# A change to a kernel

A Trainium2 kernel in Tile. Each change is traced through the code before it is run; then its result is given, and at the end why.

## The inputs

From the reference program:

~~~python
D_MODEL = 1024
BATCH = 1
SEQ = 1024
DEPTH = 1
DEC_BATCH = 8
DEC_SEQ = 1
PAST_LEN = 256
PAGE_SIZE = 128
N_HEADS = 16
HEAD_DIM = 64
KV_HEADS = 4
Q_PER_KV = N_HEADS // KV_HEADS
ATTN_SCALE = HEAD_DIM ** -0.5
IDX_HEADS = 8
IDX_DIM = 64
IDX_SCALE = IDX_DIM ** -0.5
IDX_W_SCALE = IDX_HEADS ** -0.5
TOPK_MAX = 256
QBLK = 128
D_SGU = D_MODEL
SGU_GROUPS = 8
SGU_CH = D_SGU // SGU_GROUPS
CHUNK = 128
D_FF = 4 * D_MODEL
PLE_DIM = 256
EPS = 1e-6
IN_SPLITS = (N_HEADS * HEAD_DIM, KV_HEADS * HEAD_DIM, KV_HEADS * HEAD_DIM,
             IDX_HEADS * IDX_DIM, IDX_DIM, IDX_HEADS, D_SGU, D_SGU, D_MODEL, D_MODEL)
IN_WIDTH = sum(IN_SPLITS)
kernel_name = "dsa_gmlp_gated_hybrid_step"
_first_inputs = setup_inputs
_narrow_inputs = setup_inputs
~~~

The reference program's inputs, by name, type and shape:

~~~text
x_prompt: float32 [1, 1024, 1024]
x_sample: float32 [8, 1, 1024]
cache_k: float32 [1, 20, 128, 4, 64]
cache_v: float32 [1, 20, 128, 4, 64]
cache_kidx: float32 [1, 20, 128, 64]
page_table: int32 [8, 2]
p_prompt: float32 [1, 1, 1024, 256]
p_sample: float32 [1, 8, 1, 256]
g_mix: float32 [1, 1024]
w_in: float32 [1, 1024, 6216]
g_q: float32 [1, 64]
g_k: float32 [1, 64]
g_sgu: float32 [1, 1024]
w_s: float32 [1, 8, 128, 128]
b_s: float32 [1, 8, 128]
w_o: float32 [1, 1024, 1024]
g_ffn: float32 [1, 1024]
w_up: float32 [1, 1024, 4096]
w_down: float32 [1, 4096, 1024]
g_ple: float32 [1, 1024]
w_pg: float32 [1, 1024, 1024]
w_p: float32 [1, 256, 1024]
~~~

## The kernel

This version passes the check below. Parts that the changes do not touch are left out, as marked.

~~~python
from contextlib import ExitStack
import concourse.bass as bass
import concourse.tile as tile
from concourse import mybir
from concourse._compat import with_exitstack
from concourse.masks import make_identity
F32 = mybir.dt.float32
F32R = mybir.dt.float32r
I32 = mybir.dt.int32
AF = mybir.ActivationFunctionType
ALU = mybir.AluOpType
PSUM = bass.MemoryType.PSUM
DRAM = bass.MemoryType.DRAM
P = 128
D = 1024
S = 1024
NB = 8
T = S + NB
G = T // 3
KC = D // P
NT = S // P
HQ = 16
HKV = 4
HD = 64
HI = 8
PAST = 256
NPG = 2
LD = PAST + 1
TOPK = 256
TOPK_D = 64
FFB = 8
TH = T // 2
TQ = T // 4
# ... lines 34 to 39 stand in the diff
LEAD = 3
AHEAD = {"q": -800.0, "k": -800.0, "v": -800.0, "ga": -800.0, "vb": -800.0, "u": -1500.0}
GROUP_NS = 3530.0
TAKEN = -3.2e38
FUTURE = -3.0e38
BETWEEN = -3.1e38
HIDE = -1e30
GROUPS = [(0, G), (G, 2 * G), (2 * G, 3 * G)]
LATE = [(TOPK, TOPK + (T - TOPK) // 2), (TOPK + (T - TOPK) // 2, T)]
class Counted:
    def __init__(self, eng, count):
        self._eng, self._count = eng, count
    def __getattr__(self, name):
        fn = getattr(self._eng, name)
        def call(*args, **kw):
            self._count(name, args, kw)
            return fn(*args, **kw)
        return call
@with_exitstack
def step_kernel(ctx, tc, xT, pT, w_in, w_o, w_up, w_down, w_pg, w_p, gv, gqk, wsT, b_s,
                cache_k, cache_v, cache_ki, pages, yT, kT, kiT, v_nat, vn_nat, vnsT):
    nc = tc.nc
    act, pool, sp = nc.scalar, nc.gpsimd, nc.sync
    clock = {"pe": 0.0, "dve": 0.0, "pump": False}
    def columns(ap):
        n = 1
        for d in ap.shape[1:]:
            n *= d
        return n
    def count_pe(name, args, kw):
        if name == "transpose":
            clock["pe"] += 108.0
        else:
            n = columns(args[2])
            clock["pe"] += n / 2.4 + 3.0 if args[2].dtype == F32R else max(n / 0.6, 215.0)
    def count_dve(name, args, kw):
        out = kw.get("in_values") if name == "match_replace" else kw.get("in_") if name == "max" else None
        if out is None:
            out = kw["out"] if "out" in kw else args[0]
        if not clock["pump"]:
            clock["dve"] = max(clock["dve"], clock["pe"])
        clock["dve"] += 1.05 * columns(out) + 70.0
    pe, dve = Counted(nc.tensor, count_pe), Counted(nc.vector, count_dve)
    cst = ctx.enter_context(tc.tile_pool(name="cst", bufs=1))
    big = ctx.enter_context(tc.tile_pool(name="slots", bufs=1))
    sml = ctx.enter_context(tc.tile_pool(name="small", bufs=1))
    ps = ctx.enter_context(tc.tile_pool(name="ps", bufs=1, space=PSUM))
    drm = ctx.enter_context(tc.tile_pool(name="drm", bufs=1, space=DRAM))
    ctx.enter_context(tc.manual_schedule())
    def slot(name, shape=(P, T), dt=F32):
        return big.tile(list(shape), dt, name=name, tag="s", bufs=NSLOT)
    def part(name):
        return big.tile([P, G], F32, name=name, tag="part", bufs=3)
    def wide(name, dt=F32):
        return big.tile([P, KC, T], dt, name=name, tag="wide", bufs=1)
    def small(name, shape, dt=F32, bufs=1):
        return sml.tile(list(shape), dt, name=name, tag=name, bufs=bufs)
    def bank(name):
        return ps.tile([P, 512], F32, name=name, tag="mm", bufs=4)
    def bank2(name):
        return ps.tile([P, 1024], F32, name=name, tag="big", bufs=2)
    mm = pe.matmul
    deferred = []
    background = []
    def later(n, fn):
        deferred.append([n, fn])
    def pump(ahead):
        clock["pump"] = True
        while background and clock["dve"] < clock["pe"] + GROUP_NS + ahead:
            try:
                if next(background[0]) is None:
                    break
            except StopIteration:
                background.pop(0)
        clock["pump"] = False
    paced = []
    tiny = []
    def drip():
        if tiny:
            tiny.pop(0)()
    def tick(ahead=None):
        for gen in list(paced):
            if next(gen, None) is None:
                paced.remove(gen)
        due = []
        for d in deferred:
            d[0] -= 1
            if d[0] <= 0:
                due.append(d)
        for d in due:
            deferred.remove(d)
            d[1]()
        while tiny:
            drip()
        if ahead is not None:
            pump(ahead)
    def flush():
        while deferred or tiny:
# ... lines 138 to 144 stand in the diff
    pauses = (w_in.shape[0], at_pg)
    raws, halves = {}, {}
    at = [0]
    def load_weight(n):
        if n < len(plan) and n not in raws:
            src, k, _ = plan[n]
            raws[n] = slot("wraw", [P, k, P])
            sp.dma_start(out=raws[n], in_=src)
    def split_weight(n):
        if n < len(plan) and n not in halves:
            load_weight(n)
            _, k, eng = plan[n]
            hi = slot("whi", [P, k, P], F32R)
            lo = slot("wlo", [P, k, P], F32R)
            act.copy(hi, raws[n])
            eng.tensor_tensor(out=lo, in0=raws[n], in1=hi.bitcast(F32), op=ALU.subtract)
            halves[n] = (hi, lo)
    def weight():
        n = at[0]
        at[0] += 1
        split_weight(n)
        if n + 1 not in pauses:
            split_weight(n + 1)
            if n + 2 not in pauses:
                load_weight(n + 2)
        return halves.pop(n)
    def dense(A, groups=GROUPS, W=None, base=0):
        hi, lo = W or weight()
        n = len(A[0])
        for a, b in groups:
            p = bank("acc")
            for k in range(n):
                for w, x in ((hi, A[0]), (hi, A[1]), (lo, A[0])):
                    mm(p[:, :b - a], w[:, base + k, :], x[k][:, a:b],
                       start=(k == 0 and w is hi and x is A[0]), stop=(k == n - 1 and w is lo))
            yield a, b, p[:, :b - a]
    def dense_in_step(A, jobs, hook=None, lag=0, ks=range(KC)):
        n = len(A[0])
        for step in range(n + lag * (len(jobs) - 1)):
            for j, ((hi, lo), groups, outs) in enumerate(jobs):
                at_ = step - lag * j
                if not 0 <= at_ < n:
                    continue
                k = ks[at_]
                for w, x in ((hi, A[0]), (hi, A[1]), (lo, A[0])):
                    for (a, b), p in zip(groups, outs):
                        mm(p[:, :b - a], w[:, k, :], x[k][:, a:b],
                           start=(at_ == 0 and w is hi and x is A[0]), stop=(at_ == n - 1 and w is lo))
            if hook:
                hook(step)
        return [[(a, b, p[:, :b - a]) for (a, b), p in zip(groups, outs)] for _, groups, outs in jobs]
# ... lines 196 to 200 left out
    def token_sums(sq, sel, then, make, wait):
        p = make("hst")
        for j in range(4):
            mm(p[32 * j:32 * j + 32, :QT], sel, sq[:, 2 * P * j:2 * P * j + QT], start=True, stop=True)
# ... lines 205 to 215 left out
    def inv_rms(sq, n, name, then, make=bank2, wait=later):
        r = small(name, [P, NT + 1])
        pool.memset(r, 1.0)
        def power(prompt, new):
            dve.tensor_scalar(by_pairs(r[:, :NT]), prompt[:, :, :, 0], 1.0 / n, EPS, op0=ALU.mult, op1=ALU.add)
            dve.tensor_scalar(r[:NB, NT:], new[:, 0:1], 1.0 / n, EPS, op0=ALU.mult, op1=ALU.add)
            pool.tensor_tensor(out=r, in0=r, in1=half[:, :NT + 1], op=ALU.pow)
            then(r)
        token_sums(sq, ones, power, make, wait)
# ... lines 225 to 234 left out
    def across(out, col):
        n = col.shape[0]
# ... lines 237 to 239 left out
    x0s = [slot("x0") for _ in range(KC)]
    sp.dma_start(out=raws[0][:, :FIRST], in_=w_in[0][:, :FIRST])
# ... lines 242 to 246 left out
    sp.dma_start(out=raws[0][:, FIRST:], in_=w_in[0][:, FIRST:])
# ... lines 248 to 265 left out
    for _ in range(WARM):
# ... lines 267 to 272 left out
    def square_input(k):
        if k % 2:
            act.activation(x0s[k], x0s[k], AF.Square)
# ... lines 276 to 279 left out
    for k in range(KC):
# ... lines 281 to 283 left out
        xh.append(h)
        xl.append(l)
# ... lines 286 to 294 left out
    for k in range(1, KC):
        dve.tensor_tensor(out=accsq, in0=accsq, in1=x0s[k], op=ALU.add)
# ... lines 297 to 358 left out
    def index_pages():
# ... lines 360 to 364 left out
        dve.tensor_scalar(idx, pf[:, :NB * NPG], float(P), pf[:, NB * NPG:], op0=ALU.mult, op1=ALU.add)
# ... lines 366 to 372 left out
    at[0] = 2
    qb = bank2("acc2")
    both = dense_in_step(X, [(halves.pop(0), GROUPS, [bank("acc") for _ in GROUPS]),
                             (halves.pop(1), LATE, [qb[:, :512], qb[:, 512:]])], lag=LAG)
# ... lines 377 to 381 left out
    paced.append(pages_)
# ... lines 383 to 398 left out
    def score_tiles(tiles):
        behind = None
        n = 0
        for i in tiles:
            L = (i + 1) * P
            mask[i] = m = mask_tile(i)
            for h in range(HI):
# ... lines 406 to 414 left out
                def behind(m=m, rl=rl, h=h, i=i, L=L):
                    if h == 0:
                        dve.tensor_scalar(m, rl, wi[:, i, h:h + 1], None, op0=ALU.mult)
                    else:
                        dve.scalar_tensor_tensor(out=m, in0=rl, scalar=wi[:, i, h:h + 1], in1=m,
                                                 op0=ALU.mult, op1=ALU.add)
                    if h == HI - 1:
                        pool.affine_select(out=m[:, L - P:], in_=m[:, L - P:], pattern=[[-1, P]],
                                           compare_op=ALU.is_ge, fill=FUTURE, base=0, channel_multiplier=1)
                        scored.add(i)
# ... lines 425 to 437 left out
    def take_tiles(tiles):
        while not all(i in scored for i in tiles):
            yield None
        for _ in range(TOPK // 8):
# ... lines 442 to 447 left out
        for i in tiles:
            dve.tensor_scalar(mask[i], mask[i], BETWEEN, HIDE, op0=ALU.is_gt, op1=ALU.mult)
            done.add(i)
        yield 1
    paced.append(score_tiles(range(2, NT)))
# ... lines 453 to 459 left out
    def head_scale(sq, f, then=None):
        def sums():
            pool.memset(f, 1.0)
            token_sums(sq, pair, factor, bank, later)
        def factor(prompt, new):
# ... lines 465 to 467 left out
            dve.tensor_scalar(f, f, 1.0 / HD, EPS, op0=ALU.mult, op1=ALU.add)
# ... lines 469 to 473 left out
        later(2, sums)
# ... lines 475 to 477 left out
    def square_heads(c, sq, a, b, p):
        act.activation(sq[:, a:b], p, AF.Square)
        if b == T:
            act.copy(dq[:, c, :], p[:, S - a:])
    for c in range(KC):
        qs, sq = [slot("qs", dt=F32R) for _ in range(2)], slot("sq")
        for a, b, p in dense(X):
            split_heads(qs, a, b, p, lambda: square_heads(c, sq, a, b, p))
# ... lines 486 to 488 left out
        head_scale(sq, s_q[:, c])
    dks = [None, None]
    def key_block(c, kr, sq):
# ... lines 492 to 520 left out
        head_scale(sq, f, spread)
    for c in range(HKV // 2):
        kr, sq = slot("kr"), slot("sq")
        for a, b, p in dense(X):
            act.copy(kr[:, a:b], p)
            act.activation(sq[:, a:b], p, AF.Square)
            tick(AHEAD["k"])
        key_block(c, kr, sq)
    vts = []
    vdec = small("vdec", [NB, HKV * HD])
    def value_block(c, vr):
# ... lines 532 to 535 left out
        vts.append(vt)
# ... lines 537 to 553 left out
    def decode():
        while pages_ in paced:
# ... lines 556 to 581 left out
        while len(paced) > 1 or deferred:
# ... lines 583 to 588 left out
        for b in range(NB + 1):
            if b:
                mm(lg[:NB * HI, :LD], zqi[:, b - 1].rearrange("p a c -> p (a c)"), kbs.pop(b - 1),
# ... lines 592 to 618 left out
        zqs = [slot("zq", [P, NB, NB * HQ]) for _ in range(2)]
# ... lines 620 to 643 left out
        for b in range(NB + 1):
            if b:
                kb = kbs.pop(b - 1)
# ... lines 647 to 663 left out
        dve.tensor_tensor_reduce(out=pr, in0=sd[:, :LD], in1=dm, scale=1.0, scalar=FUTURE, op0=ALU.add,
# ... lines 665 to 690 left out
        for n in range(2):
            for step in range(-1, NPG):
                for j in range(4):
                    b = 4 * n + j
                    rows = slice(b * HQ, (b + 2) * HQ)
                    if step < 0:
                        w, v = pnt[:, rows], vdec
                    else:
                        w, v = ptd[:, step * P:][:, rows], pgs[b - b % 2][:, (b % 2) * 2 + step, :]
                    mm(po[32 * j:32 * j + 32, n * PAST:(n + 1) * PAST], w, v, start=(step < 0),
                       stop=(step == NPG - 1), skip_group_check=True)
# ... lines 702 to 707 left out
        for _ in range(4):
# ... lines 709 to 719 left out
    paced.append(decode())
    project_values()
    for g in range(NT):
# ... lines 723 to 727 left out
        pool.tensor_scalar(sg, sg, 0.5, 0.5, op0=ALU.mult, op1=ALU.add)
# ... lines 729 to 731 left out
    for g in range(NT):
        vb = vba[:, g, :]
        sq = vacc if g == 0 else slot("sq")
        for a, b, p in dense(X):
            dve.tensor_tensor(out=vb[:, a:b], in0=p, in1=R[:, a:b], op=ALU.mult)
            act.activation(vb[:, a:b], vb[:, a:b], AF.Gelu_apprx_tanh)
            act.activation(sq[:, a:b], vb[:, a:b], AF.Square)
            act.activation(vb[:, a:b], vb[:, a:b], AF.Copy, scale=gvt[:, 1, g:g + 1])
            tick(AHEAD["vb"])
        if g:
            pool.tensor_tensor(out=vacc, in0=vacc, in1=sq, op=ALU.add)
# ... lines 743 to 774 left out
    def mix_out(g, vn):
# ... lines 776 to 779 left out
        dve.scalar_tensor_tensor(out=mx[:, :S].rearrange("p (n t) -> p n t", t=P),
                                 in0=p.rearrange("p (n t) -> p n t", t=P), scalar=0.5,
                                 in1=bh[:, g, :].unsqueeze(1).to_broadcast([P, NT, P]),
                                 op0=ALU.mult, op1=ALU.add)
        dve.tensor_scalar(mx[:, S:], vnd[:, g, :], w00[:, g:g + 1], bh[:, g, 0:1], op0=ALU.mult, op1=ALU.add)
# ... lines 785 to 792 left out
    def load_queries(i):
        qsts[i] = [slot("qst", [P, KC, P], F32R) for _ in range(2)]
# ... lines 795 to 804 left out
    def sgu_gate(g, groups=GROUPS, W=None):
        u, mx = us.pop(g), mixed.pop(g)
        for a, b, p in dense(X, groups, W):
# ... lines 808 to 810 left out
            dve.scalar_tensor_tensor(out=mx[:, a:b], in0=sg, scalar=1.0, in1=mx[:, a:b],
                                     op0=ALU.add, op1=ALU.mult)
# ... lines 813 to 833 left out
    while paced:
# ... lines 835 to 845 left out
    class Op:
        def __init__(self, eng, ns, fn, deps=(), prio=0.0, lag=0.0):
# ... lines 848 to 851 left out
            self.end = None
            self.on = None
            ops.append(self)
        def start(self, n, free):
            t = free[self.eng[n]]
            for d in self.deps:
                t = max(t, d.end + d.lag + (LAT if d.on != self.eng[n] else 0.0 if d.on == "PE" else LAT2))
            return t
    def emit():
        free = dict.fromkeys(engines, 0.0)
        todo = list(ops)
        while todo:
            ready = []
            for o in todo:
                if any(d.end is None for d in o.deps):
                    continue
                e, t, n = min((o.start(n, free) + o.ns[n], o.start(n, free), n) for n in range(len(o.eng)))
                ready.append((t, o.prio, len(ready), o, e, n))
            first = min(r[0] for r in ready)
            best = min((r for r in ready if r[0] <= first + SLACK), key=lambda r: (r[1], r[0]) if SLACK else r[:2])
            t, _, _, o, e, n = best
            o.end, o.on = e, o.eng[n]
# ... lines 874 to 878 left out
    for a, b in GROUPS[NG:]:
        rest = {}
        def project(eng, k, a, b, rest):
            if k == 0:
                rest["p"] = bank("acc")
# ... lines 884 to 892 left out
        def times(eng, a, b, rest):
            eng.scalar_tensor_tensor(out=mx_last[:, a:b], in0=rest["sg"], scalar=1.0, in1=mx_last[:, a:b],
                                     op0=ALU.add, op1=ALU.mult)
# ... lines 896 to 906 left out
    for tiles in pairs:
        rounds = [i for i in tiles if i not in done]
        if rounds:
            gen = takers[tiles]
            for _ in range(left(tiles)):
# ... lines 912 to 921 left out
    def unit_ops(n, i, c):
# ... lines 923 to 944 left out
        def masked(eng, h):
# ... lines 946 to 950 left out
            env["p"].append(s)
            eng.tensor_tensor_reduce(out=s, in0=env["sc", h][:, :L], in1=mask[i], scale=1.0, scalar=FUTURE,
                                     op0=ALU.add, op1=ALU.max, accum_out=env["mx"][:, h:h + 1])
# ... lines 954 to 962 left out
        some = 2 if L <= 512 else 1
        for h0 in range(0, 4, some):
# ... lines 965 to 968 left out
            s_ops.append(so)
            for h in hs:
                mo = Op("DVE", 1.06 * L + 60, lambda e, h=h: masked(e, h), [so, back3, taken.get(i)], prio)
                bo = Op("DVE", 75.0, lambda e, h=h: bias(e, h), [mo], prio)
                exps.append(Op("ACT", 1.06 * L + 240, lambda e, h=h: exponential(e, h), [bo], prio))
            s_used.append(mo)
# ... lines 975 to 1007 left out
        for j in range(i + 1):
            to = Op("PE", 430.0, lambda e, j=j: turn(e, j),
                    exps + [t_ops[-1] if t_ops else None, t_used[-2] if len(t_used) >= 2 else None], prio + T_LAST)
            t_ops.append(to)
            ko = Op(("ACT", "DVE"), (500.0, 620.0), lambda e, j=j: keep(e, j),
                    [to, pv_ops[-3] if len(pv_ops) >= 3 else None], prio - 0.5)
            t_used.append(ko)
            pv_ops.append(Op("PE", 460.0, lambda e, j=j: values(e, j),
                             [ko, gt, pv_ops[-1] if pv_ops else None], prio))
        lasts.append(t_ops[-1])
        def merge(eng):
            eng.tensor_tensor(out=env["g2"], in0=env["po"][:, :256].rearrange("p (a t) -> p a t", a=2),
                              in1=env["g2"], op=ALU.mult)
        def add(eng):
            eng.tensor_tensor(out=m[:, 2 * c:2 * c + 2, cols], in0=env["g2"], in1=env["ms"], op=ALU.add)
        mg = Op("DVE", 340.0, merge, [pv_ops[-1]], prio - 0.5)
        ends.append(Op("Pool", 700.0, add, [mg], prio))
    for n, (i, c) in enumerate(units):
        if i not in q_ops:
            query_ops(i, [lasts[n - 4]] if n >= 4 else [], n - 8.0)
        unit_ops(n, i, c)
    def new_rows(eng):
        ga, ms = small("gad", [P, KC, NB]), small("msd", [P, KC, NB])
        sp.dma_start(out=ga, in_=sga_d[:, :, S:])
        sp.dma_start(out=ms, in_=msgu_d[:, :, S:])
        eng.tensor_tensor(out=od, in0=od, in1=ga, op=ALU.mult)
        eng.tensor_tensor(out=m[:, :, S:], in0=od, in1=ms, op=ALU.add)
    new = Op("Pool", 500.0, new_rows, [lasts[2], gated_out], 2.0)
    Op("SP", 60.0, lambda e: load_weight(at[0]), [lasts[-8]], 0.0)
    mh, ml = [None] * KC, [None] * KC
    def m_hi(eng, k):
        mh[k] = slot("mh", dt=F32R)
        eng.copy(mh[k], m[:, k, :])
    def m_lo(eng, k):
        ml[k] = slot("ml", dt=F32R)
        eng.tensor_tensor(out=ml[k], in0=m[:, k, :], in1=mh[k].bitcast(F32), op=ALU.subtract)
    sw = Op("ACT", 950.0, lambda e: split_weight(at[0]), [lasts[-5]], len(units) - 5.0, lag=1000.0)
    for k in range(KC):
        done_ = [e for e, (i, c) in zip(ends, units) if c == k // 2] + [new]
        hi = Op("ACT", 960.0, lambda e, k=k: m_hi(e, k), done_ + [sw], len(units) - 4.0 + k // 2 + 1.5)
        Op("DVE", 1150.0, lambda e, k=k: m_lo(e, k), [hi], len(units) - 4.0 + k // 2 + 1.5)
    emit()
    x1_d = drm.tile([P, KC, T], F32, name="x1_d")
    W0 = weight()
    x1a = wide("x1")
    x1 = [x1a[:, k, :] for k in range(KC)]
    for k in range(KC):
        sp.dma_start(out=x1[k], in_=xT[k])
    def in_step(A, hook=None, W=None, ks=range(KC)):
        return dense_in_step(A, [(W or weight(), GROUPS, [bank("acc") for _ in GROUPS])], hook, ks=ks)[0]
    class Norm:
        def __init__(self, gi, name, x):
            self.gi, self.name, self.x = gi, name, x
# ... lines 1061 to 1074 stand in the diff
        def keep(self, r):
            self.r = r
        def hook(self, k):
            if k == 3:
                inv_rms(self.acc, D, "r_" + self.name, self.keep, wait=lambda n, fn: setattr(self, "turn", fn))
            if k == 4:
                self.turn()
            if k == KC - 1:
                self.R = along_tokens(self.r, "R_" + self.name)
    def by_halves(ap):
        return ap.rearrange("p (s c) -> p s c", s=2)
    class Pair:
        def __init__(self, name, one):
            self.one = one
            if one:
                t = bank2(name)
                self.at = [t[:, 512 * s:512 * s + TQ] for s in range(2)]
                self.all = by_halves(t)[:, :, :TQ]
            else:
                self.at = [bank(name)[:, :TQ] for _ in range(2)]
        def views(self, *aps):
            if self.one:
                return [(self.all, *map(by_halves, aps))]
            return [(self.at[s], *(ap[:, TQ * s:TQ * s + TQ] for ap in aps)) for s in range(2)]
        def to(self, out, first):
            for p, o in self.views(out):
                if first:
                    act.copy(o, p)
                else:
                    dve.tensor_tensor(out=o, in0=p, in1=o, op=ALU.add)
        def plus(self, out, other):
            for p, o, x in self.views(out, other):
                dve.tensor_tensor(out=o, in0=p, in1=x, op=ALU.add)
    xop = {}
    xg = {}
    def scale(k):
        if k == KC - 1:
            xg[k] = slot("xg")
        else:
            xg[k] = x1[k]
        act.activation(xg[k], x1[k], AF.Copy, scale=gvt[:, 2, k:k + 1])
    def quarter(kk, r, c):
        return xg[kk + 4 * r][:, c * TH:c * TH + TH]
    def less(out, x, y):
        dve.tensor_tensor(out=out, in0=x, in1=y, op=ALU.subtract)
    def x_pieces(which):
        for i, kk in which:
            x_sum(i, kk)
        for i, kk in which:
            xop[i, kk] = op = slot("xop", [P, 2, TH], F32R)
            act.copy(op[:, 0], quarter(kk, *AT[i]))
        for i, kk in which:
            less(xop[i, kk][:, 1], quarter(kk, *AT[i]), xop[i, kk][:, 0].bitcast(F32))
    AT = ((0, 0), (0, 0), (1, 0), (1, 1), (0, 1), (1, 1), (1, 0))
    def x_sum(i, kk):
        b11, b12, b21, b22 = (quarter(kk, r, c) if i > 1 or not r else None for r in range(2) for c in range(2))
        if i == 1:
            less(b11, b12, b11)
        elif i == 4:
            less(b12, b22, b12)
        elif i == 5:
            less(b22, b22, b11)
        elif i == 6:
            less(b21, b21, b22)
    wraws, wsum, wop = {}, {}, {}
    USTEPS = [(f, j) for f in range(FFB) for j in range(2)]
    def up_load(n):
        if n < len(USTEPS):
            f, j = USTEPS[n]
            wraws[n] = [slot("uraw", [P, KC, P]) for _ in range(2)]
            for r in range(2):
                sp.dma_start(out=wraws[n][r], in_=w_up[4 * f + j + 2 * r])
    def up_sums(n, last=False):
        if n < len(USTEPS):
            top, low = wraws[n]
            a11, a12, a21, a22 = top[:, :4], top[:, 4:], low[:, :4], low[:, 4:]
            if last:
                pool.tensor_tensor(out=wsum[n][:, :4], in0=a12, in1=wsum[n][:, 4:], op=ALU.subtract)
                return
            wsum[n] = w = slot("us", [P, KC, P])
            pool.tensor_tensor(out=w[:, :4], in0=a21, in1=a22, op=ALU.add)
            pool.tensor_tensor(out=w[:, 4:], in0=w[:, :4], in1=a11, op=ALU.subtract)
            pool.tensor_tensor(out=a21, in0=a11, in1=a21, op=ALU.subtract)
    def up_split(g):
        n, i = divmod(g, 7)
        if n < len(USTEPS):
            top, low = wraws[n]
            s_ = wsum[n]
            src = (top[:, :4], s_[:, :4], top[:, 4:], s_[:, :4], low[:, :4], s_[:, 4:], low[:, 4:])[i]
            wop[g] = op = slot("uop", [P, 2, 4, P], F32R)
            act.copy(op[:, 0], src)
            dve.tensor_tensor(out=op[:, 1], in0=src, in1=op[:, 0].bitcast(F32), op=ALU.subtract)
            if i == 1:
                up_sums(n, True)
    M = (mh, ml)
# ... lines 1170 to 1179 stand in the diff
        for a, b, p in blocks:
            dve.tensor_tensor(out=x1[k][:, a:b], in0=p, in1=x1[k][:, a:b], op=ALU.add)
            for _ in range(2):
                if xq and k > 1:
                    x_pieces([xq.pop(0)])
        sp.dma_start(out=x1_d[:, k, :], in_=x1[k])
# ... lines 1186 to 1191 stand in the diff
            if k - 1 < 4:
                xq += [(0, k - 1), (1, k - 1)]
# ... lines 1194 to 1204 stand in the diff
    h_d = drm.tile([FFB - 1, 4, 2, P, 2, TH], F32, name="h_d")
    hs_d = drm.tile([FFB - 1, 3, P, 2, TH], F32, name="hs_d")
    e_d = drm.tile([P, KC, T], F32, name="e_d")
    hw = x1a
    own_ops = {}
    pieces = []
    def operands(f, j, top, low):
        b11, b12 = top[:, :TH], top[:, TH:]
        b21, b22 = low[:, :TH], low[:, TH:]
        def keep(i, src):
            def piece():
                if f != DOWN[0] and i > 3:
                    sp.dma_start(out=hs_d[f, i - 4, :, j, :], in_=src)
                    return
                op = slot("hop", [P, 2, TH], F32R)
                act.copy(op[:, 0], src)
                less(op[:, 1], src, op[:, 0].bitcast(F32))
                if f == DOWN[0]:
                    own_ops[i, j] = op
                else:
                    sp.dma_start(out=h_d[f, i, :, :, j, :].rearrange("h p t -> p h t"), in_=op.bitcast(F32))
            return piece
        def sub(out, x, y):
            return lambda: less(out, x, y)
        return [keep(0, b11), sub(b11, b12, b11), keep(1, b11), keep(2, b21), keep(3, b22), sub(b12, b22, b12),
                keep(4, b12), sub(b22, b22, b11), keep(5, b22), sub(b21, b21, b22), keep(6, b21)]
    loaded = {}
    def embed_load(g):
        if g not in loaded:
            loaded[g] = [slot("pe") for _ in range(2)], slot("pwraw", [P, 4, 2, P])
            es, raw = loaded[g]
            for k in range(2):
                sp.dma_start(out=es[k], in_=pT[k])
            sp.dma_start(out=raw, in_=w_p[4 * g:4 * g + 4].rearrange("c p k m -> p c k m"))
        return loaded[g]
    def embed(g):
        es, raw = embed_load(g)
        ph, pl = [], []
        for e in es:
            ph.append(slot("ph", dt=F32R))
            act.copy(ph[-1], e)
        hi = slot("pwhi", [P, 4, 2, P], F32R)
        act.copy(hi, raw)
        def low(k):
            l = slot("pl", dt=F32R)
            pl.append(l)
            dve.tensor_tensor(out=l, in0=es[k], in1=ph[k].bitcast(F32), op=ALU.subtract)
        lo = slot("pwlo", [P, 4, 2, P], F32R)
        lows = [lambda: low(0), lambda: low(1),
                lambda: dve.tensor_tensor(out=lo, in0=raw, in1=hi.bitcast(F32), op=ALU.subtract)]
        def project(n):
            e = slot("e")
            for a, b, p in dense((ph, pl), W=(hi[:, n], lo[:, n])):
                act.activation(e[:, a:b], p, AF.Copy, scale=0.5)
                yield
            sp.dma_start(out=e_d[:, 4 * g + n, :], in_=e)
        return lows, [project(n) for n in range(4)]
    steps = [(f, o) for f in DOWN for o in range(4)]
    draw, dhalf, ds = {}, {}, {}
    def down_load(n):
        if n < len(steps):
            f, o = steps[n]
            draw[n] = slot("draw", [P, 4, 2, P])
            sp.dma_start(out=draw[n], in_=w_down[f, o])
    def down_sums(n):
        if n < len(steps):
            w = draw[n]
            a11, a12, a22, a21 = (w[:, q] for q in range(4))
            ds[n] = s_ = slot("ds", [P, 4, 2, P])
            pool.tensor_tensor(out=s_[:, 0], in0=a21, in1=a22, op=ALU.add)
            pool.tensor_tensor(out=s_[:, 1], in0=s_[:, 0], in1=a11, op=ALU.subtract)
            pool.tensor_tensor(out=s_[:, 2], in0=a11, in1=a21, op=ALU.subtract)
            pool.tensor_tensor(out=s_[:, 3], in0=a12, in1=s_[:, 1], op=ALU.subtract)
    def down_hi(n, part_):
        if n < len(steps):
            src = ds[n] if part_ else draw[n][:, :3]
            k = 4 if part_ else 3
            hi = slot("dhi", [P, k, 2, P], F32R)
            act.copy(hi, src)
            dhalf[n, part_] = [hi, None]
    def down_lo(n, part_):
        if n < len(steps):
            src = ds.pop(n) if part_ else draw[n][:, :3]
            k = 4 if part_ else 3
            hi = dhalf[n, part_][0]
            lo = slot("dlo", [P, k, 2, P], F32R)
            dve.tensor_tensor(out=lo, in0=src, in1=hi.bitcast(F32), op=ALU.subtract)
            dhalf[n, part_][1] = lo
    def along_banks(r, name):
        R = slot(name)
        for h in range(2):
            p = bank("rb")
            for t in range(4):
                c = 4 * h + t
                pe.transpose(p[:, t * P:(t + 1) * P], r[:, c:c + 1].to_broadcast([P, P]), ident)
            act.copy(R[:, 512 * h:512 * h + 512], p)
        q = bank("rbd")
        pe.transpose(q[:, :NB], r[:NB, NT:NT + 1].to_broadcast([NB, P]), ident[:NB, :NB])
        act.copy(R[:, S:], q[:, :NB])
        return R
    def up_product(n, i, pair, start, between=None):
        w = wop.pop(7 * n + i)
        for kk in range(4):
            if between and kk == 2:
                between()
            x = xop[i, kk]
            for l, r in ((0, 0), (0, 1), (1, 0)):
# ... lines 1312 to 1319 stand in the diff
        c11, c12, c21, c22 = top[:, :TH], top[:, TH:], low[:, :TH], low[:, TH:]
        u = slot("u0", [P, TH]) if n == 0 else hw[:, 2, TH * (n % 2):TH * (n % 2) + TH]
        end = n == len(USTEPS) - 1
        tiles = {}
        def close_top():
            dve.scalar_tensor_tensor(out=c12, in0=c12, scalar=0.0, in1=n1.R[:, TH:], op0=ALU.max, op1=ALU.mult)
            act.activation(top, top, AF.Square)
# ... lines 1327 to 1333 stand in the diff
                x_pieces(FIRST_X[i])
            if i:
# ... lines 1336 to 1350 stand in the diff
            if n == 0 and i == 2:
                between = lambda: n1.turn()
            if n == 0 and i == 6:
                def between():
                    n1.R = along_banks(n1.r, "R_1")
            name = "adadcbc"[i]
            if i in (0, 1, 4, 5):
                tiles[name] = Pair("p" + name, name in "ad")
            t = tiles[name]
            up_product(n, i, t, i in (0, 1, 4, 5), between)
            if n == 0 and i == 1:
                inv_rms(n1.acc, D, "r_1", n1.keep, make=bank, wait=lambda _, fn: setattr(n1, "turn", fn))
            if i == 0:
                t.to(u, True)
                if squared:
                    x = squared.pop()
                    act.activation(x, x, AF.Square)
            elif i == 1:
                t.to(c22, True)
            if i == (6 if n == 0 else 3):
                for p, o, r in tiles["a"].views(c11, n1.R[:, :TH]):
                    dve.scalar_tensor_tensor(out=o, in0=p, scalar=0.0, in1=r, op0=ALU.max, op1=ALU.mult)
            if i == 4:
                t.to(c22, False)
            elif i == 5:
                t.to(u, False)
                tiles["d"].plus(c12, u)
                if n:
                    close_top()
                dve.tensor_tensor(out=c22, in0=c22, in1=u, op=ALU.add)
            elif i == 6:
                t.plus(c21, u)
                if n == 0:
                    close_top()
                dve.scalar_tensor_tensor(out=low, in0=low, scalar=0.0, in1=n1.R, op0=ALU.max, op1=ALU.mult)
                if end:
                    act.activation(low, low, AF.Square)
                else:
                    squared.append(low)
        while pieces and not end:
            pieces.pop(0)()
        pieces += operands(f, j, top, low)
    ops = {DOWN[0]: own_ops}
    late = {}
    def split_op(f, i):
        if (f, i) in late:
            raw = late.pop((f, i))
            hl = [slot("hop", [P, 2, TH], F32R) for _ in range(2)]
            act.copy(hl[0], raw)
            less(hl[1], raw, hl[0].bitcast(F32))
            for j in range(2):
                ops[f][i, j] = (hl[0][:, j], hl[1][:, j])
    def load_op(f, i):
        if f is None:
            return
        if i > 3:
            late[f, i] = raw = slot("hraw", [P, 2, TH])
            sp.dma_start(out=raw, in_=hs_d[f, i - 4])
            return
        hl = [slot("hop", [P, 2, TH], F32R) for _ in range(2)]
        for h in range(2):
            sp.dma_start(out=hl[h].bitcast(F32), in_=h_d[f, i, h])
        d = ops.setdefault(f, {})
        for j in range(2):
            d[i, j] = (hl[0][:, j], hl[1][:, j])
    def right(f, i, j):
        op = ops[f][i, j]
        return op if isinstance(op, tuple) else (op[:, 0], op[:, 1])
    def product(n, f, i, w, pair, start):
        hi, lo = dhalf[n, w[0]]
        hi, lo = hi[:, w[1]], lo[:, w[1]]
        for j in range(2):
            xh, xl = right(f, i, j)
            for l, x in ((hi, xh), (hi, xl), (lo, xh)):
                for s in range(2):
                    mm(pair.at[s], l[:, j, :], x[:, TQ * s:TQ * s + TQ],
                       start=(start and j == 0 and l is hi and x is xh),
# ... lines 1428 to 1441 stand in the diff
    for n, (f, o) in enumerate(steps):
        down_load(n + 2)
        first, last = f == DOWN[0], f == DOWN[-1]
        follows = None if last else DOWN[DOWN.index(f) + 1]
        c11, d12 = acc[:, 2 * o, :TH], acc[:, 2 * o, TH:]
        c21, c22 = acc[:, 2 * o + 1, :TH], acc[:, 2 * o + 1, TH:]
        u2 = u2s[o // 2][:, o % 2]
        if o == 1:
            for i in range(2):
                load_op(follows, i)
        if o:
            load_op(follows, o + 3)
        if last and o == 0:
            n2 = Norm(3, "2", [acc[:, 2 * (k % 4) + k // 4, :] for k in range(KC)])
        add_x1 = n - X1_AT if 0 <= n - X1_AT < KC else None
        if add_x1 is not None:
            xr = slot("xr")
            r = 2 * ((o + 2) % 4) + add_x1 // 4
            sp.dma_start(out=xr, in_=x1_d[:, r // 2 + 4 * (r % 2), :])
        def free(i):
            if o == 3 and i in (2, 3):
                load_op(follows, i)
        end = n == len(steps) - 1
        if end:
            lows, last_embed = embed(1)
            load_weight(at_pg)
            load_weight(at_pg + 1)
# ... lines 1469 to 1477 stand in the diff
            lows.pop(0)()
        down_sums(n + 1)
        down_hi(n + 1, 0)
        product(n, f, 2, A12, a, False)
        a.to(c11, first)
        free(2)
        if o > 1:
            split_op(follows, o + 2)
        product(n, f, 3, S4, d, False)
        d.to(d12, first)
        free(3)
        if end:
            lows.pop(0)()
        down_lo(n + 1, 0)
        down_hi(n + 1, 1)
        split_op(f, 6)
        c = Pair("pc", False)
        product(n, f, 4, S3, c, True)
        c.to(c22, False)
        free(4)
        b = Pair("pb", False)
# ... lines 1499 to 1504 stand in the diff
        product(n, f, 6, A22, c, False)
        c.to(c21, first)
        free(6)
        dhalf.pop((n, 0))
        dhalf.pop((n, 1))
        draw.pop(n)
        if add_x1 is not None:
            pool.tensor_tensor(out=acc[:, r, :], in0=acc[:, r, :], in1=xr, op=ALU.add)
        if o == 3:
            ops.pop(f)
        if last:
            def close(o=o, d12=d12, u2=u2):
                dve.tensor_tensor(out=d12, in0=d12, in1=u2, op=ALU.add)
# ... lines 1518 to 1527 stand in the diff
    for block in last_embed:
        for _ in block:
            if splits:
                splits.pop(0)()
    X2 = (n2.hi, n2.lo)
    x2 = n2.x
    for k in range(KC):
        e = slot("e")
        sp.dma_start(out=e, in_=e_d[:, k, :])
        z = slot("y")
        for a, b, p in (dense(X2) if k else in_step(X2, n2.hook, ks=ks)):
            dve.tensor_tensor(out=z[:, a:b], in0=p, in1=n2.R[:, a:b], op=ALU.mult)
            act.activation(z[:, a:b], z[:, a:b], AF.Tanh, scale=0.5)
            dve.scalar_tensor_tensor(out=z[:, a:b], in0=z[:, a:b], scalar=1.0, in1=e[:, a:b],
                                     op0=ALU.add, op1=ALU.mult)
            eng = dve if k == KC - 1 else pool
            eng.tensor_tensor(out=z[:, a:b], in0=z[:, a:b], in1=x2[k][:, a:b], op=ALU.add)
            if k == KC - 1:
                sp.dma_start(out=yT[k][:, a:b], in_=z[:, a:b])
        if k < KC - 1:
            sp.dma_start(out=yT[k], in_=z)
def kernel(x_prompt, x_sample, cache_k, cache_v, cache_kidx, page_table, p_prompt, p_sample, g_mix, w_in,
           g_q, g_k, g_sgu, w_s, b_s, w_o, g_ffn, w_up, w_down, g_ple, w_pg, w_p):
    import numpy as np
    import concourse.bacc as bacc
    from concourse.bass_utils import run_bass_kernel_spmd
    def lay(a):
        return np.ascontiguousarray(np.asarray(a))
    def chunks(w):
        k, m = w.shape
        return lay(w.reshape(k // P, P, m // P, P).transpose(2, 1, 0, 3))
    def feature_major(a, b):
        a = np.concatenate([np.asarray(a).reshape(S, -1), np.asarray(b).reshape(NB, -1)], 0)
        return lay(a.T.reshape(-1, P, T))
    wi_ = np.asarray(w_in)[0]
    edges = np.cumsum([0, 1024, 256, 256, 512, 64, 8, 1024, 1024, 1024, 1024])
    wq, wk, wv, wqi, wki, wwi, wu, wvb, wga, wgb = [wi_[:, a:b] for a, b in zip(edges[:-1], edges[1:])]
    first = np.concatenate([wki, wwi, np.zeros((D, P - HD - HI), wi_.dtype)], 1)
    ugb = [wu[:, :P]]
    for g in range(NT):
        ugb += [wu[:, (g + 1) * P:(g + 2) * P]] * (g + 1 < NT) + [wgb[:, g * P:(g + 1) * P]]
    w_in_t = chunks(np.concatenate([first, wqi, wq, wk, wv, wga, wvb] + ugb, 1))
    wd = np.asarray(w_down)[0].reshape(FFB, 2, 2, P, 2, 4, P).transpose(0, 5, 3, 4, 1, 2, 6)
    wd = np.stack([wd[:, :, :, a, b] for a, b in ((0, 0), (0, 1), (1, 1), (1, 0))], 3)
    gvec = np.stack([np.asarray(g)[0].reshape(KC, P) for g in (g_mix, g_sgu, g_ffn, g_ple)], 0)
    ins = {
        "xT": feature_major(x_prompt, x_sample),
        "pT": feature_major(p_prompt, p_sample),
        "w_in": w_in_t,
# ... lines 1577 to 1595 left out
    args = {n: nc.dram_tensor(n, a.shape, mybir.dt.from_np(a.dtype), kind="ExternalInput").ap()
# ... lines 1597 to 1612 left out
~~~

## The check

Each version is built for the chip and then run in the instruction-level simulator with its race detector on. The run must end, and the outputs must be finite and agree with the reference within bounds. A version can fail by a data race, a semaphore race, a deadlock, NaN or inf, wrong values, a read of memory that it has not written, or a refusal by the build. The simulator fills memory that was never written with NaN and refuses most reads of bytes that still belong to an earlier tile. Tile gives a tile its slot at its first write; tiles of one tag take their slots in the order in which the code first writes them, while other ready work may be reordered; a deadlock over slots is found when the kernel is built.

## Change 1, to the kernel above

~~~diff
--- before.py
+++ after.py
@@ -34,6 +34,7 @@
 DOWN = [FFB - 1] + list(range(FFB - 1))
 X1_AT = 12
 EPS = 1e-6
+QKV = range(5, 17)
 NG, FILL = 2, 3.0
 LAT, LAT2, SLACK, S_FIRST, T_LAST = 180.0, 60.0, 0.0, 1.5, 0.1
 NSLOT = 40
@@ -138,7 +139,7 @@
             while tiny:
                 drip()
             tick()
-    plan = [(w_in[c], KC, pool if c > 1 else dve) for c in range(w_in.shape[0])]
+    plan = [(w_in[c], KC, dve if c < 2 or c in QKV else pool) for c in range(w_in.shape[0])]
     plan += [(w_o[c], KC, dve) for c in range(KC)]
     at_pg = len(plan)
     plan += [(w_pg[c], KC, dve) for c in range(KC)]
@@ -1061,14 +1062,19 @@
             self.hi, self.lo = [None] * KC, [None] * KC
             self.acc = slot("acc")
             self.n = 0
-        def square(self, k):
+            self.sums = []
+        def square(self, k, eng=None):
             self.n += 1
             if self.n == 1:
                 act.activation(self.acc, self.x[k], AF.Square)
-            else:
-                sq = slot("sq")
-                act.activation(sq, self.x[k], AF.Square)
-                dve.tensor_tensor(out=self.acc, in0=self.acc, in1=sq, op=ALU.add)
+                return
+            sq = slot("sq")
+            act.activation(sq, self.x[k], AF.Square)
+            eng = eng or (dve if self.n == KC else pool)
+            self.sums.append(lambda: eng.tensor_tensor(out=self.acc, in0=self.acc, in1=sq, op=ALU.add))
+        def add_squares(self):
+            while self.sums:
+                self.sums.pop(0)()
         def split(self, k):
             self.hi[k], self.lo[k] = slot("nh", dt=F32R), slot("nl", dt=F32R)
             split_scaled(self.x[k], self.hi[k], self.lo[k], gvt[:, self.gi, k:k + 1])
@@ -1170,10 +1176,10 @@
     n1 = Norm(2, "1", x1)
     xq = []
     for k in range(KC):
-        if k == 4:
-            up_load(0)
-        if k == 6:
-            up_sums(0)
+        if k in (3, 4):
+            up_load(k - 3)
+        if k in (5, 6):
+            up_sums(k - 5)
         blocks = in_step(M, W=W0 if k == 0 else None) if k in (0, KC - 1) else dense(M)
         while xq and k == KC - 1:
             x_pieces([xq.pop(0)])
@@ -1186,6 +1192,7 @@
         if k == KC - 1:
             scale(k)
         n1.square(k)
+        n1.add_squares()
         if k:
             if k < KC - 1:
                 scale(k - 1)
@@ -1194,11 +1201,10 @@
             elif k - 1 == 4:
                 xq += [(i, 0) for i in range(2, 7)]
             elif k - 1 == 5:
-                xq += [(2, 1), (3, 1)]
+                xq += [(i, 1) for i in range(2, 7)]
         if k == KC - 2:
             for g in range(LEAD):
                 up_split(g)
-            up_load(1)
             scale(k)
             xq += [(2, 2), (3, 2)]
     X1 = (n1.hi, n1.lo)
@@ -1312,8 +1318,7 @@
                 for s_ in range(2):
                     mm(pair.at[s_], w[:, l, kk, :], x[:, r, TQ * s_:TQ * s_ + TQ],
                        start=(start and kk == 0 and l + r == 0), stop=(kk == 3 and l == 1), skip_group_check=not start)
-    FIRST_X = {1: [(2, 3), (3, 3)], 2: [(4, 1), (4, 2)], 3: [(4, 3), (5, 1)],
-               4: [(5, 2), (5, 3), (6, 1)], 5: [(6, 2), (6, 3)]}
+    FIRST_X = {1: [(2, 3), (3, 3)], 2: [(4, 2), (4, 3)], 3: [(5, 2)], 4: [(5, 3), (6, 2)], 5: [(6, 3)]}
     squared = []
     for n, (f, j) in enumerate(USTEPS):
         top, low = (hw[:, 0, :], hw[:, 4, :]) if n % 2 == 0 else (hw[:, 1, :], hw[:, 5, :])
@@ -1327,7 +1332,7 @@
         for i in range(7):
             if i == 0 and n:
                 up_load(n + 1)
-            if i == 4:
+            if i == 4 and n:
                 up_sums(n + 1)
             up_split(7 * n + i + LEAD)
             if n == 0 and i in FIRST_X:
@@ -1336,15 +1341,15 @@
                 for _ in range(2):
                     if pieces:
                         pieces.pop(0)()
-            if end and i == 0:
+            if end and i == 2:
                 embed_load(0)
-            if end and i == 1:
-                lows, first_embed = embed(0)
-            if end and 0 < i < 4:
-                lows.pop(0)()
             if end and i == 3:
                 down_load(0)
                 down_load(1)
+            if end and i == 4:
+                lows, first_embed = embed(0)
+            if end and i > 3:
+                lows.pop(0)()
             if end and i == 6:
                 down_sums(0)
             between = None
@@ -1428,14 +1433,13 @@
                        stop=(j == 1 and l is lo), skip_group_check=not start)
     A11, A12, A22 = (0, 0), (0, 1), (0, 2)
     S1, S2, S3, S4 = (1, 0), (1, 1), (1, 2), (1, 3)
-    for at_, step in zip((7, 8, 11, 12), [lambda i=i, part_=part_: i(0, part_) for part_ in range(2)
-                                          for i in (down_hi, down_lo)]):
+    for at_, step in zip((3, 4, 9, 10), [lambda i=i, part_=part_: i(0, part_) for part_ in range(2)
+                                         for i in (down_hi, down_lo)]):
         pieces.insert(at_, step)
     for block in first_embed:
         for _ in block:
-            for _ in range(2):
-                if pieces:
-                    pieces.pop(0)()
+            if pieces:
+                pieces.pop(0)()
     acc = wide("acc")
     u2s = [slot("u2", [P, 2, TH]) for _ in range(2)]
     n2 = None
@@ -1469,9 +1473,13 @@
         a = Pair("pa", True)
         product(n, f, 0, A11, a, True)
         a.to(u2, first)
+        if pieces:
+            pieces.pop(0)()
         d = Pair("pd", True)
         product(n, f, 1, S1, d, True)
         d.to(c22, first)
+        while pieces:
+            pieces.pop(0)()
         if last and o:
             close()
         if end:
@@ -1499,6 +1507,8 @@
         product(n, f, 5, S2, b, True)
         b.to(u2, False)
         free(5)
+        if last:
+            n2.add_squares()
         if end:
             lows.pop(0)()
         down_lo(n + 1, 1)
@@ -1518,10 +1528,11 @@
                 both = acc[:, 2 * o + 1, :].rearrange("p (s c) -> p s c", s=2)
                 dve.tensor_tensor(out=both, in0=both, in1=u2.unsqueeze(1).to_broadcast([P, 2, TH]), op=ALU.add)
                 for k in (o, o + 4):
-                    n2.square(k)
+                    n2.square(k, dve)
             if o == 2:
                 embed_load(1)
     close()
+    n2.add_squares()
     ks = [0, 4, 1, 5, 2, 6, 3, 7]
     splits = [lambda k=k: n2.split(k) for k in ks]
     splits.insert(1, lambda: split_weight(at_pg))
~~~

### Trace

1. The hunks, in order.
 - `QKV` and `plan`: low-half subtractions of `w_in` chunks 5 to 16 move from Pool to DVE.
 - `Norm.square`: the addition into `acc` is deferred into `self.sums`; `add_squares` issues it on DVE or Pool.
 - Output-projection loop: `up_load(0)`, `up_load(1)` at k=3, 4; `up_sums(0)`, `up_sums(1)` at k=5, 6; `xq` takes (2..6, 1). Tag "s" (40 slots).
 - `FIRST_X`, and `if i == 4 and n`: fewer pieces in n=0, no second `up_sums(1)`.
 - Last up step: embed work moves to i=2 and i=4..6.
 - `pieces.insert` at 3, 4, 9, 10; one piece per embed block instead of two.
 - Down loop: leftover pieces run after `a.to` and after `d.to`; tag "wide" (1 buffer) is involved.
 - n2: squares summed on DVE later.

2. Is the moved split legal? `eng.tensor_tensor(out=lo, in0=raws[n], in1=hi.bitcast(F32), ...)` already runs on DVE for c<2 with the same SBUF tiles. `QKV` is module-level, defined before the call. This closes.

3. Does every deferred addition run, once, before the sum is used? In the n1 loop `n1.square(k)` is followed at once by `n1.add_squares()`. Counts 2 to 7 go to Pool and 8 to DVE; `acc` and `sq` are SBUF. `eng` and `sq` are locals of one call, so each lambda keeps its own tile. For n2, `n2.square(k, dve)` sits in `close`; the sums are drained after product 5 of each last-f step, and after the final `close()` by `n2.add_squares()`. `n2` is created at `last and o == 0`, before the first drain. `n2.hook` runs later. Closed.

4. Are all x pieces made before use, in order per kk? `xq` yields (0,kk),(1,kk) for kk 0..3, then (2..6,0), then (2..6,1), then (2,2),(3,2): 8+5+5+2=20. `FIRST_X` adds 2+2+1+2+1=8, total 28=7*4. For kk=2 the order is 2,3 | 4 at i=2 | 5 at i=3 | 6 at i=4; for kk=3 it is 2,3 at i=1 | 4 at i=2 | 5 at i=4 | 6 at i=5. Product 4 has its pieces at i=2, product 5 at i=4, product 6 at i=5. `xg[5]` comes from `scale(5)` in iteration k=6, before the new (2..6,1) are popped in k=7. The values are right.

5. Do `up_sums` and `up_split` match? `up_sums(1)` at k=6 follows `up_load(1)` at k=4. `up_split(8)` reads `wsum[1]`, present. The n=0 call is suppressed, the n=1, i=4 call makes `wsum[2]`. Closed for names.

6. Tag "s" in k=6, program order. At the end of k=6: mh, ml 16; halves for k=7, 2; `acc` 1; xop 8+5=13; uraw 4; us 2. Sum 38. `up_split(0)` and `up_split(1)` bring 40; `up_split(2)` wants a 41st while its source `top[:, 4:]` is still live. Before the change, uraw was 2 and us 1 there, so the third uop made 38. Is this a cycle? The slots of mh and ml go free as the k=7 matmuls run. Those are on PE, their weights were split at the start of k=6, and their banks are freed by DVE additions issued earlier. A wait of the ACT copy for PE therefore resolves if PE is allowed to proceed past it. It is tight, but no cycle among engine queues follows from it.

7. Last up step, n=15. `lows` is bound at i=4 and popped at i=4, 5, 6, three entries for three pops. The xop tiles are freed four per product, so later embed tiles lower the pressure. `down_load(0)` at i=3 precedes `down_sums(0)` at i=6. Closed.

8. Pieces by hand. The pieces of n=14 are 11, and n=15 pops two for each of i=1..6, so none remain. `operands(7, 1)` adds 11. After the inserts the list has 15:
 k0, sub, k1, hi0, lo0, k2, k3, sub, k4, hi1, lo1, sub, k5, sub, k6.
 `first_embed` has 4 blocks of 3 groups, so 12 pops. Before the change it was up to 24, which drained everything. Now 3 remain: `keep(5, b22)`, `sub(b21, b21, b22)`, `keep(6, b21)`. The operands for products 0 and 1 and both dhalf pairs of step 0 exist, so the products have their data.

9. What do the leftovers read? `b21` and `b22` are halves of `low`, which is `hw[:, 5, :]` for n=15, and `hw = x1a`, made by `wide("x1")`. `acc = wide("acc")` has the same tag, `bufs=1`. Can acc be written while those reads are pending? No: acc's first write must wait until hw has been released by all its accessors.

10. Order in down step 0. `a.to(u2, first)` writes a tile of tag "s". Then one piece, `keep(5)`. Then `product(n, f, 1, S1, d, True)` and `d.to(c22, first)`, where `c22 = acc[:, 2 * o + 1, TH:]`. With `first` true, `Pair.to` does `act.copy(o, p)`: this is the first write of acc. Only after it comes `while pieces: pieces.pop(0)()`, with `sub(b21, ...)` on DVE, writing hw, and `keep(6, b21)`, whose first instruction is `act.copy(op[:, 0], src)` reading hw.

11. Is there a way out? The write of acc on ACT waits for the release of hw. The release waits for `keep(6)`'s copy, which stands behind that write on the same ACT queue. The Trainium skill states that ScalarE's queue is strict FIFO, so the later copy cannot overtake at run time. The only escape is a reordering of the two ACT instructions when the kernel is built, since `keep(6)` does not depend on `d.to`. The kernel enters `tc.manual_schedule()` and paces its own emission, which points to the written order being kept; its definition is not printed. With that order the cycle is acc write → hw release → `keep(6)` → acc write.

12. Remaining places: the while loop drains all pieces before product 5 and product 6, so `own_ops[5, 1]` and `own_ops[6, 1]` would exist in time. The n2 `sq` tiles are held from `close` to after product 5, one or two at a time; no cycle is shown there.

13. Weighing: values, names and engine rules hold. Step 6 exceeds 40 slots in written order, but other queues can drain it. Step 10 is the firm fault: a single-buffer tag is rewritten before the old tile's last readers on the same queue. The forecast is a deadlock over slots found at build, with some doubt left for reordering by the builder.

Verdict before the run: it deadlocks (chance of passing: 23 in 100).

### Result

The version deadlocked.

~~~text
DeadlockException: Deadlock detected!
Tile acc_14317 (needed by I-14352, InstTensorCopy from kernel.py::1108) is waiting for a slot of tag 'wide' of pool 'slots' (bufs=1); all of that tag's slots are held by x1_9466.
If the tiles on a line above must be live at the same time, raise bufs= for their tag or give some of them another tag.
  line 1610, in kernel: with tile.TileContext(nc) as tc:
~~~

## Trying a fix

Step 11 of the trace found this cycle. Tile acc_14317, first written by I-14352 in `Pair.to` through `d.to(c22, first)`, waits for the one 'wide' buffer, held by x1_9466, alias `hw`. The leftover pieces must be issued between product 1 and that write.

~~~diff
--- before.py
+++ after.py
@@ -1478,7 +1478,7 @@
         d = Pair("pd", True)
         product(n, f, 1, S1, d, True)
-        d.to(c22, first)
         while pieces:
             pieces.pop(0)()
+        d.to(c22, first)
         if last and o:
             close()
~~~

In down step 0, `a.to(u2, first)` writes only `u2`. Now `keep(5)`, the subtraction and `keep(6)` all precede acc's first write, so x1_9466 can be released. Products 0 and 1 already have their operands, and products 5 and 6 come later. Only two `hop` tiles of tag "s" move relative to `d.to`; a rough count stays under 40. The remaining risk is a later slot or value fault that this deadlock hid. Chance of passing: 86 in 100.

The patched version passed the check.

The pass confirms that the order of acc's first write and the drain was the fault, in the simulator and not on a chip. The patch cures it and gives up no part of the change. Two statements were off. The first is "Only two `hop` tiles": `keep(5)` already preceded `d.to`, so only the one `hop` tile of `keep(6)` moves. "Must be issued between product 1 and that write" is too narrow: any place before the write breaks this cycle.

## Why change 1 failed

A tile of a tag with `bufs=1` gets its slot at its first write, which waits for every access to the tile before it. A last reader written behind that write on the same in-order queue closes a cycle when the written order is kept, as it is here under `tc.manual_schedule()`. The first-write rule comes from the check's text. Before the change, the embed loop could pop up to 24 pieces and emptied the list of 15 before `acc` existed.

On a chip. The build stops while the instructions are being ordered, so no program exists and nothing reaches a chip.

The trace in hindsight. The forecast was right. Step 10 decided it, using step 8's count of 15 minus 12 and step 9's shared tag. Step 1 is loose: "one piece per embed block instead of two" should be one per yield, three per block; step 8 counts it correctly. Step 11 inferred that `tc.manual_schedule()` keeps the written order; both runs agree with that. Step 6 left its 41st slot open: the patched version keeps that code and passed, so the doubt closes for this check.

To carry over. When a change thins out the draining of a deferred-work list, count what is left and check that no piece touching the old tile of a one-buffer tag has to wait, through its queue or its data, for the first write of the next tile of that tag. Issuing all such pieces before that write makes sure of it.
